# A change to a kernel

A Trainium2 kernel in raw Bass. Each change is traced through the code before it is run; then its result is given, and at the end why.

## The inputs

From the reference program:

~~~python
D_MODEL = 1024
BATCH = 1
SEQ = 256
DEPTH = 2
GRID_W = 64
CTX_LEN = 256
N_MIXERS = 2
HEAD_DIM = 64
DA_HEADS = D_MODEL // (2 * HEAD_DIM)
NA_HEADS = D_MODEL // HEAD_DIM
NA_WIN_ROWS = 8
NA_WIN_COLS = 16
D_FF = ((8 * D_MODEL + 3 * 256 - 1) // (3 * 256)) * 256
ROPE_THETA = 10000.0
Q_BLOCK = 128
EPS = 1e-6
DEPTH_2 = 1
D_CONV = D_MODEL
CONV_WIDTH = 3
MLA_HEADS = 8
QK_NOPE = 128
QK_ROPE = 64
V_HEAD = 128
Q_LORA = 256
KV_LORA = 128
MEM_LEN = 256
MEM_HEADS = 4
MEM_HEAD_DIM = D_MODEL // MEM_HEADS
N_EXPERTS = 16
EXPERT_FF = 1024
CAPACITY_FACTOR = 2
IN_COLS = 3 * D_CONV + Q_LORA + KV_LORA + QK_ROPE + 2 * D_MODEL
_drawn_inputs = setup_inputs
def setup_inputs(seed=0):
    out = dict(first_inputs(seed))
    for name, value in second_inputs(seed + 1).items():
        if name != "x":
            out[name + "_2"] = value
    return out
def setup_inputs(seed=0):
    import zlib
    import numpy as np
    out = dict(_drawn_inputs(seed))
    spreads = {}
    factors = {'norm_mix': 2.88,
     'da_lambda_q1': 4.303,
     'da_lambda_k1': 8.0,
     'da_subln': 3.575,
     'na_rpb': 8.0,
     'norm_mix_g_2': 2.962,
     'conv_b_2': 5.307,
     'q_norm_g_2': 8.0,
     'kv_norm_g_2': 8.0,
     'b_gate_2': 5.979,
     'norm_mem_g_2': 8.0,
     'norm_memkv_g_2': 8.0,
     'norm_moe_g_2': 3.894,
     'norm_final_g_2': 2.828}
    for name, (base, spread) in spreads.items():
        noise = np.random.default_rng([zlib.crc32(name.encode()), seed]).standard_normal(out[name].shape)
        drawn = base * np.exp(spread * noise) if base else spread * noise
        out[name] = __import__('jax').numpy.asarray(drawn.astype(out[name].dtype))
    for name, factor in factors.items():
        out[name] = (out[name] * factor).astype(out[name].dtype)
    return out
~~~

## The kernel

This version passes the check below. Parts that the changes do not touch are left out, as marked.

~~~python
from contextlib import ExitStack
import numpy as np
import concourse.bass as bass
from concourse import mybir
F32 = mybir.dt.float32
I32 = mybir.dt.int32
U32 = mybir.dt.uint32
ALU = mybir.AluOpType
ACT = mybir.ActivationFunctionType
AX = mybir.AxisListType
P = 128
D = 1024
KC = D // P
CTX = 256
LAT = 256
TOK = CTX + LAT
# ... lines 17 to 20 left out
HD = 64
# ... lines 22 to 29 left out
SLOTS = 8
UNIT = KC * P
EARLY = 12
WIDE = FC // 2 * P
_COLS = [("mix0", 8), ("mix1", 8), ("ffn0", 8), ("ffn1", 8), ("final", 8), ("mix2", 8), ("mem", 8), ("memkv", 8),
# ... lines 35 to 41 left out
_CONST = [("ident", 128), ("ones", 128), ("rot_a", 128), ("rot_b", 128), ("cos", LAT), ("sin", LAT), ("mask", GRID_W), ("inv", 3 * 32), ("token", 2), ("halves", 2)]
CONST, _n = {}, 0
for _name, _w in _CONST:
    CONST[_name] = (_n, _n + _w)
    _n += _w
# ... lines 47 to 55 stand in the diff
            return "used", self.u0 + (c + 1) * self.units // self.chunks
        cs, us = self.share
        if us and c % cs == cs - 1:
            return "used", self.u0 + (c // cs + 1) * us
        return "chunk", self.k0 + (c - c // cs if us else c) + 1
def plan():
# ... lines 62 to 75 stand in the diff
        *ada(1, 1),
        Stage("q1", ("wqkv1", 0), 8, 8, "A"), Stage("k1", ("wqkv1", 8), 8, 8, "A"),
        Stage("v1", ("wqkv1", 16), 8, 8, "A", share=(4, 4)),
        Stage("wo1", ("wo1", 0), 8, 8, "D"),
        *ada(1, 2),
        Stage("gu1", ("gu1", 0), 2 * FC, 2 * FC, "AD"), Stage("down1", ("down1", 0), 16, 8, "D", WIDE),
        Stage("win", ("win", 0), 27, 27, "A"), Stage("wing", ("win", 27), 16, 16, "A"),
        Stage("winr", ("win", 43), 1, 1, "A"),
        Stage("uq", ("uq", 0), 3, 12, "A", share=(4, 1)), Stage("uk", ("ukv", 0), 1, 8, "A", share=(8, 1)),
        Stage("uv", ("ukv", 1), 1, 4, "A", share=(4, 1)),
        Stage("conv", ("conv_out", 0), 8, 8, "D"), Stage("mla", ("mla_out", 0), 8, 8, "D"),
        Stage("mix", ("mix_out", 0), 8, 8, "D"),
        Stage("memq", ("memq", 0), 8, 8, "A"), Stage("memo", ("memo", 0), 8, 8, "D"),
        Stage("experts", None, 0, 0, "D"),
    ]
    Stage.readers.clear()
    unit = chunk = a = d = k = 0
    for s in stages:
        s.u0, s.c0, s.a0, s.d0, s.k0 = unit, chunk, a, d, k
        for c in range(s.chunks):
            by = s.owner[c % len(s.owner)]
            Stage.readers.append((by, (a if by == "A" else d) + c // len(s.owner) + 1))
        unit += s.units
        chunk += s.chunks
        a += {"A": s.chunks, "D": 0, "AD": s.chunks // 2}[s.owner]
        d += {"D": s.chunks, "A": 0, "AD": s.chunks // 2}[s.owner]
# ... lines 102 to 105 left out
class Steps:
    def __init__(self, eng, sem):
        self.eng, self.sem, self.n = eng, sem, 0
# ... lines 109 to 112 left out
def diffusion_moe_kernel(nc, t, out, stop=None):
    st = plan()
    ctx = ExitStack()
    with ctx:
# ... lines 117 to 120 left out
        ring = sb("ring", [P, SLOTS, WIDE])
# ... lines 122 to 125 left out
        work = sb("work", [P, 6144])
# ... lines 127 to 129 left out
        scond = sb("scond", [P, KC, 32])
# ... lines 131 to 137 left out
        ps = ctx.enter_context(nc.psum_tensor("ps", [P, 8, 512], F32))
# ... lines 139 to 141 left out
        def col(name, k=0, n=1):
            a = COL[name][0] + k
            return cols[:, a:a + n]
        ident, ones = const("ident"), const("ones")
        thirty = sb("thirty", [P, 1])
# ... lines 147 to 152 stand in the diff
        hid = big[:, 0:FC * TOK].rearrange("p (k t) -> p k t", k=FC)
        stats = work[:, 4608:5120]
        stats2 = work[:, 5120:6144].rearrange("p (b t) -> p b t", b=2)
        silu_out = work[:, 5120:6144].rearrange("p (b t) -> p b t", b=2)
        ropet = work[:, 0:2048].rearrange("p (b c t) -> p b c t", b=4, c=2)
# ... lines 158 to 162 left out
        memk = aux[:, 8192:10240].rearrange("p (c t) -> p c t", c=8)
        memv = aux[:, 10240:12288].rearrange("p (k d) -> p k d", k=2)
        x2 = xn[:, :, 0:LAT]
        h2 = hT[:, :, lat]
        memT = big[:, 0:KC * LAT].rearrange("p (k t) -> p k t", k=KC)
        sq_heads = aux[:, 0:KC * TOK].rearrange("p (k t) -> p k t", k=KC)
        E = work[:, 0:3072].rearrange("p (b c n) -> p b c n", b=3, c=2)
        PT = work[:, 3072:5120].rearrange("p (b n) -> p b n", b=4)
# ... lines 171 to 202 left out
        s_chunk = sem("chunk_computed")
        s_freeA = sem("chunk_read_by_scalar")
        s_freeD = sem("chunk_read_by_vector")
        s_grow = sem("final_weight_loaded")
        s_acopy = sem("group_sums_in_sbuf")
        s_part = sem("group_sums")
# ... lines 209 to 215 left out
        s_bc = sem("rstd_broadcast")
# ... lines 217 to 262 left out
        for n, (name, src, dst, nk, T, g, inv, m) in enumerate(norms):
# ... lines 264 to 267 left out
        MODS = [(0, 0), (0, 3), (1, 0), (1, 3)]
        def da_jobs():
            for h in range(8):
                for q in (0, 2, 1, 3):
                    n = CTX if q < 2 else TOK
                    yield dict(
# ... lines 274 to 279 left out
                        first=q == 0, evac=xn[:, h, :] if q == 3 else None, out=(0, P, TOK))
        def na_jobs():
            for h in range(HEADS):
                o, c = 64 * (h % 2), h // 2
                yield dict(
# ... lines 285 to 290 left out
                    first=h % 2 == 0, evac=xn[:, c, 0:LAT] if h % 2 else None, out=(0, P, LAT))
        def mla_jobs():
            for h in range(MLA_H):
                o = 64 * (h % 2)
                yield dict(
# ... lines 296 to 301 left out
                    first=True, evac=x2[:, h, :], out=(0, P, LAT))
        def mem_jobs():
            for h in range(MEM_H):
                yield dict(
# ... lines 306 to 311 left out
                    first=True, evac=x2[:, 2 * h:2 * h + 2, :], out=(0, P, 2 * LAT))
# ... lines 313 to 327 left out
        def _(sp):
            sp.dma_start(memT, t["memT"]).then_inc(s_mem, 16)
# ... lines 330 to 332 left out
            def stream(src, u0, off, n, width):
                full = n // SLOTS if n > 3 * SLOTS and u0 >= SLOTS else 0
                def load(i, j):
                    s = (u0 + j) % SLOTS
                    if u0 + j >= SLOTS or not isinstance(i, int):
                        sp.wait_ge(s_used, i * SLOTS + (u0 + j - SLOTS + 1))
                    sp.dma_start(ring[:, s, 0:width], src[i * SLOTS + (off + j)]).then_inc(s_land[s], 16)
                if full:
                    with sp.Fori(0, full) as i:
                        for j in range(SLOTS):
                            load(i, j)
                for j in range(full * SLOTS, n):
                    load(0, j)
            for s in st.values():
                if s.name == "memo":
# ... lines 348 to 354 stand in the diff
                    sp.dma_start(hT[:, :, lat], t["xT"]).then_inc(s_x, 16)
            u0 = st["experts"].u0
            def pair_units(i, base, pair, first):
                for part, name in enumerate(("gate", "up", "down")):
                    for j in range(16):
                        n = 16 * part + j
                        if n < first:
                            continue
                        sp.wait_ge(s_used, i * 48 + (base + n - SLOTS + 1))
                        sp.dma_start(ring[:, (base + n) % SLOTS, 0:UNIT],
                                     t[name][i * 16 + (16 * pair + KC * (j % 2) + j // 2)])\
                          .then_inc(s_land[(base + n) % SLOTS], 16)
            pair_units(0, u0 - EARLY, 0, EARLY)
            with sp.Fori(0, NE // 2 - 1) as i:
                pair_units(i, u0 - EARLY + 48, 1, 0)
# ... lines 370 to 374 left out
        def _(pool):
# ... lines 376 to 378 left out
            pool.wait_ge(s_acopy, NORM["sub"]["n"] + 1)
# ... lines 380 to 399 left out
            pool.dma_start(grow, bass.AP(t["final2"].tensor, 0, [[0, P], [1, D]])).then_inc(s_grow, 16)
        @block.tensor
        def _(pe):
            def landed(u0, i, j, per=SLOTS):
                pe.wait_ge(s_land[(u0 + j) % SLOTS], i * (16 * per // SLOTS) + 16 * ((u0 + j) // SLOTS + 1))
            def slot(u0, j):
                return (u0 + j) % SLOTS
            def banks_read(s):
                if s.a0:
                    pe.wait_ge(s_freeA, s.a0)
                if s.d0:
                    pe.wait_ge(s_freeD, s.d0)
            def bank_free(s, i, c, per=0):
                if isinstance(i, int):
                    if s.c0 + c >= 4:
                        by, n = Stage.readers[s.c0 + c - 4]
                        pe.wait_ge(s_freeA if by == "A" else s_freeD, n)
                elif s.owner == "AD":
                    base, sm = (s.a0, s_freeA) if c % 2 == 0 else (s.d0, s_freeD)
                    pe.wait_ge(sm, i * (per // 2) + (base + c // 2 - 2 + 1))
                elif s.owner == "A":
                    pe.wait_ge(s_freeA, i * per + (s.a0 + c - 3))
                else:
                    pe.wait_ge(s_freeD, i * per + (s.d0 + c - 3))
            def bank(s, c):
                return (s.c0 + c) % 4
            def computed(s, c, mm):
                if s.raises(c)[0] == "used":
                    mm.then_inc(s_used, s.share[1])
                else:
                    mm.then_inc(s_chunk, 1)
            def rows(s, rhs, T, nk=KC, per_chunk=1, ready=None):
# ... lines 432 to 438 stand in the diff
                    for k in range(kper):
                        kk = part * kper + k
                        if ready and j < per_chunk:
                            pe.wait_ge(ready[0], ready[1] + kk)
# ... lines 443 to 448 stand in the diff
                    if rest < 4:
                        banks_read(s)
# ... lines 451 to 467 stand in the diff
                s = st[f"turn{l}{g}"]
                pe.wait_ge(s_freeA, s.a0)
                bank_free(s, 0, 0)
                for c in range(4):
                    mm = pe.transpose(ps[:, bank(s, 0), c * P:(c + 1) * P], stats[:, c * P:(c + 1) * P], ident)
                computed(s, 0, mm)
            def tokens(s, lhs, ntile, after=None):
                c = 0
                for g in range(s.units // 4):
                    for j in range(4):
                        landed(s.u0, 0, 4 * g + j)
                    s0 = slot(s.u0, 4 * g)
                    for q in range(ntile):
                        bank_free(s, 0, c)
                        for k in range(KC):
                            mm = pe.matmul(ps[:, bank(s, c), 0:512], lhs(k, q),
                                           ring[:, s0:s0 + 4, k * P:(k + 1) * P], start=k == 0, stop=k == KC - 1)
                        computed(s, c, mm)
                        if after:
                            after(c)
                        c += 1
            def norm_sums(name):
                N = NORM[name]
                nk = N["nk"]
                inv = const("inv")[:, 32 * N["inv"]:32 * N["inv"] + 32]
                for k in range(nk):
                    o = 32 * (k % 4)
                    pe.wait_ge(s_sqA, N["n0"] + k + 1)
                    if name == "sub":
                        mm = pe.matmul(ps[o:o + 32, 5 + k // 4, :], inv, sq_heads[:, k, :], start=True, stop=True)
                    else:
# ... lines 499 to 505 stand in the diff
                if name == "sub":
                    for b in range(2):
                        for q in range(nt):
                            mm = pe.transpose(ps[:, 4 + 3 * b, q * P:(q + 1) * P], stats2[:, b, q * P:(q + 1) * P],
                                              ident)
# ... lines 511 to 517 stand in the diff
                norm_sums(name)
                norm_stat(name)
                norm_bc(name)
            def norm_beside(name, l, g, turn_first=False):
                ada(l, g, 0, 8)
                norm_sums(name)
                ada(l, g, 8, 12)
                norm_stat(name)
                ada(l, g, 12, 16)
                if turn_first:
                    ada_turn(l, g)
                norm_bc(name)
                if not turn_first:
                    ada_turn(l, g)
# ... lines 532 to 542 stand in the diff
                def scores(j):
                    J, bf = jobs[j], j % 2
                    if j >= 2:
                        pe.wait_ge(s_exp, j - 1)
                    for p in range(2):
                        for n, (l, r, o, w) in enumerate(J["scores"][p]):
# ... lines 549 to 551 left out
                def turn(j):
                    J, bf = jobs[j], j % 3
                    pe.wait_ge(s_prob, j + 1)
                    for g, blocks in enumerate(J["groups"]):
# ... lines 556 to 558 left out
                        for n, (p, k) in enumerate(blocks):
                            src = E[:, bf, p or 0, k * P:(k + 1) * P]
                            mm = pe.transpose(ps[:, G % 2, n * P:(n + 1) * P], src, ident)
                        mm.then_inc(s_pt, 1)
                def values(j):
                    J = jobs[j]
                    if J["first"] and J["o"] >= 2:
                        pe.wait_ge(s_osb, J["o"] - 1)
                    for g, mms in enumerate(J["pv"]):
                        G = J["g0"] + g
                        pe.wait_ge(s_ptsb, G + 1)
                        for o, m, c, v, r, w, first, last in mms:
                            mm = pe.matmul(ps[o:o + m, 2 + J["o"] % 2, c:c + w], v, PT[:, G % 4, r:r + w],
                                           start=first, stop=last)
                        mm.then_inc(s_pv, 1)
                for i in range(a, b + 3):
# ... lines 575 to 578 left out
                    if a <= i - 3 < b:
                        values(i - 3)
            def all_read(s):
                if s.a1:
                    pe.wait_ge(s_freeA, s.a1)
                if s.d1:
                    pe.wait_ge(s_freeD, s.d1)
# ... lines 586 to 589 left out
                    mm = pe.matmul(ps[:, 4 + c % 4, n * LAT:(n + 1) * LAT], rot, a, start=True, stop=True)
                mm.then_inc(s_rope, 1)
            def heads_read(name):
                pe.wait_ge(s_osb, JOBS[name][3])
            pe.wait_ge(s_small, 48)
# ... lines 595 to 617 stand in the diff
            norm_beside("sub", 0, 2)
            rows(st["wo0"], lambda k: xn[:, k, :], TOK, ready=(s_nD, NORM["sub"]["n0"] + 1))
            norm_beside("n1", 1, 0)
            rows(st["gu0"], lambda k: xn[:, k, :], TOK, ready=(s_nA, NORM["n1"]["a0"] + 1))
            rows(st["down0"], lambda k: hid[:, k, :], TOK, nk=FC, per_chunk=2, ready=(s_freeD, st["gu0"].d0 + 1))
# ... lines 623 to 625 left out
            tokens(st["v1"], lambda k, q: xn[:, k, q * P:(q + 1) * P], 4)
            all_read(st["v1"])
# ... lines 628 to 633 left out
            rows(st["down1"], lambda k: hid[:, k, 0:LAT], LAT, nk=FC, per_chunk=2, ready=(s_freeD, st["gu1"].d0 + 1))
            norm_whole("nfm")
            rows(st["win"], lambda k: x2[:, k, :], LAT, ready=(s_nD, NORM["nfm"]["n0"] + 1))
            rows(st["wing"], lambda k: x2[:, k, :], LAT)
            rows(st["winr"], lambda k: x2[:, k, :], LAT)
            norm_sums("nq")
            norm_stat("nq")
            norm_bc("nq")
# ... lines 642 to 719 left out
            u0 = st["experts"].u0
            def product(i, base, part, lhs, ahead):
                for j in range(16):
                    k, e = j // 2, j % 2
                    n = 16 * part + j
                    if n < ahead:
                        src = early[:, n, :]
                    else:
                        pe.wait_ge(s_land[(base + n) % SLOTS], i * 96 + 16 * ((base + n) // SLOTS + 1))
                        src = ring[:, (base + n) % SLOTS, :]
# ... lines 730 to 763 left out
            pair_steps(0, 0, u0 - EARLY, EARLY)
            with pe.Fori(0, NE // 2 - 1) as i:
                pair_steps(i, 1, u0 - EARLY + 48, 0)
        def chunk_ready(eng, s, i, c, per=0):
            which, n = s.raises(c)
            eng.wait_ge(s_used if which == "used" else s_chunk, i * (per * s.units // s.chunks) + n)
        def square_inputs(name, k):
# ... lines 771 to 773 left out
            return {"nmem": (s_mem, 16), "n0": (s_x, 32), "sub": (s_osb, k + 1), "nq": (s_freeA, st["winr"].a1),
                    "nkv": (s_freeA, st["winr"].a1)}[name]
        @block.scalar
        def _(act):
            steps = Steps(act, c_act)
            def squares(name, only=None):
                N = NORM[name]
                dst, T = (sq_heads, TOK) if name == "sub" else (sq, N["src"].shape[-1])
                if N["n"] and not only:
                    act.wait_ge(s_part, N["n"])
                for k in range(N["nk"]) if only is None else (only,):
                    act.wait_ge(*square_inputs(name, k))
                    ins = act.activation(dst[:, k, 0:T], N["src"][:, k, :], ACT.Square)
# ... lines 787 to 804 stand in the diff
                for k in range(KC):
                    act.wait_ge(s_nD, N["n0"] + k + 1)
                    if N["T"] == TOK:
                        act.activation(xn[:, k, 0:CTX], xn[:, k, 0:CTX], ACT.Identity,
                                       bias=mod[:, l, 8 * part + k, 0:1])
                        dst = xn[:, k, lat]
# ... lines 811 to 818 stand in the diff
                    if bias_col is not None:
                        act.activation(d, src, func, bias=bias_col(c)).then_inc(s_freeA, 1)
                    else:
                        act.activation(d, src, func, scale=scale).then_inc(s_freeA, 1)
            def silu(s, T):
                def one(i, m):
# ... lines 825 to 827 left out
                    act.activation(silu_out[:, m % 2, 0:T], ps[:, (s.c0 + 2 * m) % 4, 0:T],
                                   ACT.Silu).then_inc(s_freeA, 1)
# ... lines 830 to 834 left out
            def exps(j):
# ... lines 836 to 839 left out
                for p in range(2):
                    mm = act.activation(E[:, j % 3, p, 0:J["n"]], ps[:, 4 + 2 * bf + p, 0:J["n"]], ACT.Exp,
                                        bias=anm[:, 2 * bf + p:2 * bf + p + 1], scale=J["scale"],
                                        accum_out=asum[:, 2 * bf + p:2 * bf + p + 1])
                mm.then_inc(s_exp, 1)
            def turned(j):
                J = jobs[j]
                for g, blocks in enumerate(J["groups"]):
# ... lines 848 to 851 left out
                    act.activation(PT[:, G % 4, 0:w], ps[:, G % 2, 0:w], ACT.Copy).then_inc(s_ptsb, 1)
            def attention(name):
                a, b, _, _ = JOBS[name]
                for i in range(a, b + 2):
# ... lines 856 to 859 left out
                    if name == "da" and i - 4 >= a and jobs[i - 4]["evac"] is not None:
                        squares("sub", jobs[i - 4]["o"])
                if name == "da":
                    for h in range(jobs[b - 3]["o"], jobs[b - 1]["o"] + 1):
                        squares("sub", h)
            squares("nmem")
            act.wait_ge(s_small, 48)
# ... lines 867 to 886 stand in the diff
            squares("n1")
            group_sums("n1")
            ada_rows(1, 0)
            shift("n1")
            silu(st["gu0"], TOK)
            squares("n2")
            group_sums("n2")
            ada_rows(1, 1)
            shift("n2")
            copy_out(st["q1"], lambda c: qk[:, c, lat], scale=0.125)
            copy_out(st["k1"], lambda c: qk[:, 8 + c, :])
            copy_out(st["v1"], lambda c: vv[:, c % 4, (c // 4) * 512:(c // 4 + 1) * 512])
            attention("na")
            squares("n3")
            group_sums("n3")
            ada_rows(1, 2)
            shift("n3")
            silu(st["gu1"], LAT)
            squares("nfm")
            group_sums("nfm")
            s = st["win"]
            rest = s.units % SLOTS
            for c in range(rest):
                chunk_ready(act, s, 0, c)
                act.activation(u[:, c, :], ps[:, (s.c0 + c) % 4, 0:LAT], ACT.Copy).then_inc(s_freeA, 1)
            with act.Fori(0, s.units // SLOTS) as i:
                for c in range(rest, rest + SLOTS):
                    chunk_ready(act, s, i, c, SLOTS)
                    act.activation(big[:, bass.ds(i * (SLOTS * LAT) + c * LAT, LAT)], ps[:, (s.c0 + c) % 4, 0:LAT],
                                   ACT.Copy).then_inc(s_freeA, 1)
# ... lines 917 to 943 left out
            act.activation(xg[:, :, 0:P], ps[:, 2:4, :].rearrange("p a (k n) -> p (a k) n", k=4),
                           ACT.Copy).then_inc(s_moeA, 1)
            act.wait_ge(s_moe, 6)
            for h in range(2):
                act.activation(gT[:, 4 * h:4 * h + 4, :].rearrange("p (a g) t -> p a (g t)", a=2),
                               ps[:, 4 + 2 * h:6 + 2 * h, :], ACT.Copy).then_inc(s_moeA, 1)
            u0 = st["experts"].u0
            def pair_steps(i, pair, base):
                act.wait_ge(s_used, i * 48 + (base + 16))
                act.activation(sg, ps[:, 4, :], ACT.Silu).then_inc(s_sg, 1)
                if isinstance(i, int):
                    for k in range(KC):
                        act.wait_ge(s_moe, 7 + k)
                        act.activation(xg[:, k, P:512], ps[:, 6 + k % 2, P:512], ACT.Copy).then_inc(s_moeA, 1)
                act.wait_ge(s_hturn, i + (pair + 1))
                act.activation(hTe, ps[:, 6, :].rearrange("p (c n) -> p c n", c=4), ACT.Copy).then_inc(s_hT, 1)
                act.wait_ge(s_used, i * 48 + (base + 48))
                act.activation(ye, ps[:, 7, :], ACT.Copy).then_inc(s_ye, 1)
# ... lines 962 to 969 left out
        def _(dve):
# ... lines 971 to 974 left out
            def newton(v, y, z):
                link(dve.tensor_scalar(y.bitcast(I32), v.bitcast(I32), -0.5, float(0x5F3759DF), ALU.mult, ALU.add))
                for _ in range(3):
# ... lines 978 to 980 left out
            def rstd(name, n):
                dve.wait_ge(s_stat, NORM[name]["n"] + 1)
                v = var[:, 0:n]
                if name == "sub":
                    for b in range(2):
                        ins = dve.tensor_scalar(
                            v[:, 16 * b:16 * b + 16].rearrange("p (j q) -> p q j", j=4),
                            ps[:, 4 + 3 * b, :].rearrange("p (q j r) -> p q j r", q=4, j=4)[:, :, :, 0], EPS, None,
                            ALU.add)
                    link(ins)
                else:
# ... lines 992 to 1002 stand in the diff
                return ps[:, 6 + diags[0] % 2, 0:nt * P]
            def broadcast(r, nt):
                diagonal(r, nt)
                return spread_row(nt)
            def norm(name):
                nt = NORM[name]["T"] // P
                rstd(name, nt)
                scale(name, broadcast(rs[:, 0:nt], nt))
            def scale(name, bc):
                N = NORM[name]
                for k in range(N["nk"]):
                    src, dst = N["src"][:, k, :], N["dst"][:, k, :]
                    if N["m"] is None:
                        ins = dve.scalar_tensor_tensor(dst, src, col(N["g"], k), bc, ALU.mult, ALU.mult)
                    elif N["T"] == TOK:
                        for c, sl in enumerate((slice(0, CTX), lat)):
                            ins = dve.scalar_tensor_tensor(dst[:, sl], src[:, sl], gain[:, N["m"], k, c:c + 1],
                                                           bc[:, sl], ALU.mult, ALU.mult)
                    else:
                        ins = dve.scalar_tensor_tensor(dst, src, gain[:, N["m"], k, 1:2], bc, ALU.mult, ALU.mult)
                    ins.then_inc(s_nD, 1)
# ... lines 1024 to 1031 stand in the diff
                chunk_ready(dve, s, 0, 0)
                src = ps[:, s.c0 % 4, :].rearrange("p (c j r) -> p j c r", c=4, j=4)
                for o in range(2):
                    ins = dve.tensor_tensor(mod[:, l, 16 * g:16 * g + 16, o].rearrange("p (j c) -> p j c", j=4),
                                            src[:, :, :, o],
                                            col("ada_b", 48 * l + 16 * g, 16).rearrange("p (j c) -> p j c", j=4),
                                            ALU.add)
                ins.then_inc(s_freeD, 1)
            def gains(m, after, g):
                l, part = MODS[m]
                dve.wait_ge(s_freeD, after.d1)
                dve.scalar_tensor_tensor(gain[:, m, :, :], mod[:, l, 8 * (part + 1):8 * (part + 2), :], 1.0,
                                         col(g, 0, 8).unsqueeze(2).to_broadcast([P, 8, 2]), ALU.add,
                                         ALU.mult).then_inc(s_gain, 1)
            def gated_add(s, l, part, T):
                for c in range(KC):
                    chunk_ready(dve, s, 0, c)
                    b = (s.c0 + c) % 4
                    if T == TOK:
                        dve.scalar_tensor_tensor(hT[:, c, 0:CTX], ps[:, b, 0:CTX], mod[:, l, 8 * part + c, 0:1],
                                                 hT[:, c, 0:CTX], ALU.mult, ALU.add)
                    dve.scalar_tensor_tensor(hT[:, c, lat], ps[:, b, T - LAT:T], mod[:, l, 8 * part + c, 1:2],
# ... lines 1054 to 1059 left out
            def products(s, T):
                def one(i, m):
                    chunk_ready(dve, s, i, 2 * m + 1, 8)
                    dve.wait_ge(s_freeA, i * 4 + (s.a0 + m + 1))
                    dve.tensor_tensor(big[:, bass.ds(i * (4 * TOK) + m * TOK, T)], silu_out[:, m % 2, 0:T],
                                      ps[:, (s.c0 + 2 * m + 1) % 4, 0:T], ALU.mult).then_inc(s_freeD, 1)
# ... lines 1066 to 1079 left out
            def maxima(j):
# ... lines 1081 to 1084 left out
                dve.tensor_scalar(anm[:, 2 * bf:2 * bf + 2], m, -J["scale"], None, ALU.mult).then_inc(s_max, 1)
# ... lines 1086 to 1099 left out
            def outs(j):
                J = jobs[j]
# ... lines 1102 to 1104 left out
                src = ps[:, 2 + J["o"] % 2, 0:J["out"][2]]
                if len(J["evac"].shape) == 3:
                    src = src.rearrange("p (a t) -> p a t", a=2)
                dve.tensor_copy(J["evac"], src).then_inc(s_osb, 1)
            def attention(name):
                a, b, _, _ = JOBS[name]
# ... lines 1111 to 1117 left out
            dve.memset(thirty[:, :], 1.0 / 32)
            dve.memset(scond[:, :, :], 0.0).then_inc(s_scond, 1)
            dve.wait_ge(s_lamin, 16)
            for a in range(2):
                link(dve.tensor_tensor(small[:, 128:192], lamv[:, 2 * a, :], lamv[:, 2 * a + 1, :], ALU.mult))
                ins = dve.tensor_reduce(lams[:, a:a + 1], small[:, 128:192], AX.X, ALU.add)
                if a == 0:
# ... lines 1125 to 1141 stand in the diff
            gains(1, st["turn02"], "ffn0")
            gated_add(st["wo0"], 0, 2, TOK)
            norm("n1")
            ada(1, 0)
            gains(2, st["turn10"], "mix1")
            products(st["gu0"], TOK)
            gated_add(st["down0"], 0, 5, TOK)
            norm("n2")
            ada(1, 1)
            attention("na")
            gated_add(st["wo1"], 1, 2, LAT)
            rstd("n3", 2)
            diagonal(rs[:, 0:2], 2)
            ada(1, 2)
            gains(3, st["turn12"], "ffn1")
            dve.wait_ge(s_gain, 5)
            scale("n3", spread_row(2))
# ... lines 1159 to 1162 left out
            newton(var[:, 0:2], rs[:, 0:2], tmp[:, 0:2])
            link(dve.tensor_tensor(var[:, 2:4], rs[:, 0:2], rs[:, 0:2], ALU.mult))
# ... lines 1165 to 1170 left out
            bc = spread_row(4)
# ... lines 1172 to 1243 left out
            u0 = st["experts"].u0
# ... lines 1245 to 1270 left out
def _rope_tables(seq, first):
    f = np.float32
    if first:
        half = HD // 2
# ... lines 1275 to 1358 left out
    for n, src in (("conv_out", "w_conv_out_2"), ("mla_out", "w_mla_out_2"), ("mix_out", "w_mix_out_2"),
                   ("memq", "w_mem_q_2"), ("memkv", "w_mem_kv_2"), ("memo", "w_mem_out_2")):
        arrays[n] = _blocks(a[src][0])
    for n, src in (("gate", "w_exp_gate_2"), ("up", "w_exp_up_2"), ("down", "w_exp_down_2")):
# ... lines 1363 to 1371 left out
~~~

## The check

Each version is built for the chip and then run in the instruction-level simulator with its race detector on. The run must end, and the outputs must be finite and agree with the reference within bounds. A version can fail by a data race, a semaphore race, a deadlock, NaN or inf, wrong values, a read of memory that it has not written, or a refusal by the build. The simulator fills memory that was never written with NaN and refuses most reads of bytes that still belong to an earlier tile.

## Change 1, to the kernel above

~~~diff
--- before.py
+++ after.py
@@ -47,9 +47,10 @@
 NCONST = _n
 class Stage:
     readers = []
-    def __init__(self, name, weights, units, chunks, owner, width=UNIT, share=None):
+    def __init__(self, name, weights, units, chunks, owner, width=UNIT, share=None, beside=None):
         self.name, self.weights, self.units, self.chunks, self.owner, self.width = (
             name, weights, units, chunks, owner, width)
+        self.beside = beside
         self.share = share
     def raises(self, c):
         if self.share is None:
@@ -62,14 +63,18 @@
     def ada(l, g):
         return [Stage(f"ada{l}{g}", (f"ada{l}", 16 * g), 16, 1, "A"),
                 Stage(f"turn{l}{g}", None, 0, 1, "D", share=(1, 0))]
+    def beside(l, g):
+        return [Stage(f"ada{l}{g}", None, 0, 1, "A")]
     stages = [
-        Stage("memk", ("memkv", 0), 8, 8, "A"),
+        Stage("memk", ("memkv", 0), 24, 8, "A", beside=(0, 0)), *beside(0, 0),
         Stage("memva", ("memkv", 8), 4, 2, "A", share=(2, 4)),
-        *ada(0, 0),
+        Stage("turn00", None, 0, 1, "D", share=(1, 0)),
         Stage("memvb", ("memkv", 12), 4, 2, "A", share=(2, 4)),
-        Stage("q0", ("wqkv0", 0), 8, 8, "A"), Stage("k0", ("wqkv0", 8), 8, 8, "A"),
+        Stage("q0", ("wqkv0", 0), 24, 8, "A", beside=(0, 1)), *beside(0, 1),
+        Stage("k0", ("wqkv0", 8), 8, 8, "A"),
+        Stage("turn01", None, 0, 1, "D", share=(1, 0)),
         Stage("v0", ("wqkv0", 16), 8, 8, "A", share=(4, 4)),
-        *ada(0, 1), *ada(0, 2),
+        *ada(0, 2),
         Stage("wo0", ("wo0", 0), 8, 8, "D"),
         *ada(1, 0),
         Stage("gu0", ("gu0", 0), 2 * FC, 2 * FC, "AD"), Stage("down0", ("down0", 0), 16, 8, "D", WIDE),
@@ -147,6 +152,7 @@
         lat = slice(CTX, TOK)
         sq = work[:, 0:KC * TOK].rearrange("p (k t) -> p k t", k=KC)
         diag = work[:, 4096:4608].rearrange("p (a b) -> p a b", b=P)
+        diag2 = work[:, 5120:5632].rearrange("p (a b) -> p a b", b=P)
         var, rs, tmp = small[:, 0:32], small[:, 32:64], small[:, 64:96]
         qk = big[:, 0:16 * TOK].rearrange("p (c t) -> p c t", c=16)
         vv = big[:, 8192:12288].rearrange("p (k d) -> p k d", k=4)
@@ -348,7 +354,12 @@
                     sp.wait_ge(s_used, st["mix"].u0 + 8)
                     for j in range(EARLY):
                         sp.dma_start(early[:, j, :], t["gate"][KC * (j % 2) + j // 2]).then_inc(s_early, 16)
-                if s.units:
+                if s.beside:
+                    l, g = s.beside
+                    for j in range(s.units // 3):
+                        stream(t[s.weights[0]], s.u0 + 3 * j, s.weights[1] + j, 1, s.width)
+                        stream(t[f"ada{l}"], s.u0 + 3 * j + 1, 16 * g + 2 * j, 2, UNIT)
+                elif s.units:
                     stream(t[s.weights[0]], s.u0, s.weights[1], s.units, s.width)
                 if s.name == "memk":
                     sp.dma_start(hT[:, :, 0:CTX], t["ctxT"]).then_inc(s_x, 16)
@@ -432,7 +443,7 @@
                 kper = nk // per_chunk
                 rest = s.units % SLOTS if s.units > 3 * SLOTS else s.units
                 def unit(i, j):
-                    c, part = j // per_chunk, j % per_chunk
+                    c, part = (j // 3, 0) if s.beside else (j // per_chunk, j % per_chunk)
                     landed(s.u0, i, j)
                     if part == 0:
                         bank_free(s, i, c, SLOTS // per_chunk)
@@ -443,6 +454,11 @@
                         mm = pe.matmul(ps[:, bank(s, c), 0:T], ring[:, slot(s.u0, j), k * P:(k + 1) * P], rhs(kk),
                                        start=kk == 0, stop=kk == nk - 1)
                     mm.then_inc(s_used, 1)
+                if s.beside:
+                    for j in range(s.chunks):
+                        unit(0, 3 * j)
+                        ada(*s.beside, 2 * j, 2 * j + 2, s)
+                    return
                 for j in range(rest):
                     unit(0, j)
                 if s.units > rest:
@@ -451,17 +467,19 @@
                     with pe.Fori(0, (s.units - rest) // SLOTS) as i:
                         for j in range(SLOTS):
                             unit(i, rest + j)
-            def ada(l, g, a=0, b=16):
+            def ada(l, g, a=0, b=16, host=None):
                 s = st[f"ada{l}{g}"]
-                if a == 0:
+                if a == 0 and not host:
                     bank_free(s, 0, 0)
                 for j in range(a, b):
                     k, part = j // 2, j % 2
-                    landed(s.u0, 0, j)
+                    n = 3 * k + 1 + part if host else j
+                    first = host.u0 if host else s.u0
+                    landed(first, 0, n)
                     for half in range(2):
                         o = 64 * part + 32 * half
-                        mm = pe.matmul(ps[o:o + 32, bank(s, 0), :], scond[:, k, :],
-                                       ring[:, slot(s.u0, j), half * 512:(half + 1) * 512], start=k == 0,
+                        mm = pe.matmul(ps[o:o + 32, 7 if host else bank(s, 0), :], scond[:, k, :],
+                                       ring[:, slot(first, n), half * 512:(half + 1) * 512], start=k == 0,
                                        stop=k == KC - 1)
                     mm.then_inc(s_used, 1)
             def ada_turn(l, g):
@@ -499,7 +517,7 @@
                         mm = pe.matmul(ps[o:o + 32, 5, 0:N["T"]], inv, sq[:, k, 0:N["T"]], start=k < 4,
                                        stop=k + 4 >= nk)
                 mm.then_inc(s_part, 1)
-            def norm_stat(name):
+            def norm_stat(name, src=stats):
                 N = NORM[name]
                 nt = N["T"] // P
                 pe.wait_ge(s_acopy, N["n"] + 1)
@@ -511,7 +529,7 @@
                 else:
                     g = 32 * min(N["nk"], 4)
                     for q in range(nt):
-                        mm = pe.matmul(ps[:, 4, q:q + 1], stats[0:g, q * P:(q + 1) * P], thirty[0:g, :], start=True,
+                        mm = pe.matmul(ps[:, 4, q:q + 1], src[0:g, q * P:(q + 1) * P], thirty[0:g, :], start=True,
                                        stop=True)
                 mm.then_inc(s_stat, 1)
             def norm_whole(name):
@@ -532,11 +550,11 @@
             diags = [0]
             def norm_bc(name):
                 N = NORM[name]
-                for _ in range(KC if name == "sub" else 1):
+                for h in range(KC if name == "sub" else 1):
                     diags[0] += 1
                     b = 6 + diags[0] % 2
                     pe.wait_ge(s_diag, diags[0])
-                    pe.matmul(ps[:, b, 0:N["T"]], ones, diag[:, 0:N["T"] // P, :], start=True,
+                    pe.matmul(ps[:, b, 0:N["T"]], ones, (diag, diag2)[h % 2][:, 0:N["T"] // P, :], start=True,
                               stop=True).then_inc(s_bc, 1)
             def attention(name):
                 a, b, _, _ = JOBS[name]
@@ -595,23 +613,21 @@
             pe.wait_ge(s_scond, 2)
             norm_whole("nmem")
             rows(st["memk"], lambda k: memT[:, k, :], LAT, ready=(s_nD, NORM["nmem"]["n0"] + 1))
-            norm_sums("n0")
-            tokens(st["memva"], lambda k, q: memT[:, k, q * P:(q + 1) * P], 2)
-            norm_stat("n0")
-            ada(0, 0)
-            norm_bc("n0")
+            tokens(st["memva"], lambda k, q: memT[:, k, q * P:(q + 1) * P], 2,
+                   lambda c: norm_sums("n0") if c == 0 else None)
             ada_turn(0, 0)
-            tokens(st["memvb"], lambda k, q: memT[:, k, q * P:(q + 1) * P], 2)
+            norm_stat("n0", stats2[:, 0, :])
+            tokens(st["memvb"], lambda k, q: memT[:, k, q * P:(q + 1) * P], 2,
+                   lambda c: norm_bc("n0") if c == 0 else None)
             rows(st["q0"], lambda k: xn[:, k, :], TOK, ready=(s_nA, NORM["n0"]["a0"] + 1))
             rows(st["k0"], lambda k: xn[:, k, :], TOK)
+            ada_turn(0, 1)
             def rotate_two(c):
                 if c == 0:
                     pe.wait_ge(s_freeA, st["k0"].a1)
                 rotate(c, [qk[:, 2 * c, lat], qk[:, 2 * c + 1, lat]], const("rot_a"))
             tokens(st["v0"], lambda k, q: xn[:, k, q * P:(q + 1) * P], 4, rotate_two)
-            ada(0, 1)
-            ada_turn(0, 1)
-            all_read(st["turn01"])
+            all_read(st["v0"])
             pe.wait_ge(s_ropeD, 8)
             attention("da")
             heads_read("da")
@@ -787,18 +803,18 @@
                     if name == "nfm":
                         ins = act.activation(dst[:, k, T:2 * T], N["src"][:, k, :], ACT.Square, scale=col("final", k))
                     ins.then_inc(s_sqA, 1)
-            def group_sums(name):
+            def group_sums(name, dst=stats):
                 N = NORM[name]
                 act.wait_ge(s_part, N["n"] + 1)
                 if name == "sub":
                     act.activation(stats2, ps[:, 5:7, :], ACT.Copy).then_inc(s_acopy, 1)
                 else:
                     g = 32 * min(N["nk"], 4)
-                    act.activation(stats[0:g, 0:N["T"]], ps[0:g, 5, 0:N["T"]], ACT.Copy).then_inc(s_acopy, 1)
-            def ada_rows(l, g):
+                    act.activation(dst[0:g, 0:N["T"]], ps[0:g, 5, 0:N["T"]], ACT.Copy).then_inc(s_acopy, 1)
+            def ada_rows(l, g, bank=None):
                 s = st[f"ada{l}{g}"]
                 chunk_ready(act, s, 0, 0)
-                act.activation(stats, ps[:, s.c0 % 4, :], ACT.Copy).then_inc(s_freeA, 1)
+                act.activation(stats, ps[:, bank or s.c0 % 4, :], ACT.Copy).then_inc(s_freeA, 1)
             def shift(name):
                 N = NORM[name]
                 l, part = MODS[N["m"]]
@@ -811,8 +827,8 @@
                     else:
                         dst = xn[:, k, 0:LAT]
                     act.activation(dst, dst, ACT.Identity, bias=mod[:, l, 8 * part + k, 1:2]).then_inc(s_nA, 1)
-            def copy_out(s, dst, T=None, scale=1.0, func=ACT.Copy, bias_col=None):
-                for c in range(s.chunks):
+            def copy_out(s, dst, scale=1.0, func=ACT.Copy, bias_col=None, only=None):
+                for c in only or range(s.chunks):
                     chunk_ready(act, s, 0, c)
                     d = dst(c)
                     src = ps[:, (s.c0 + c) % 4, 0:d.shape[-1]]
@@ -867,20 +883,22 @@
             act.wait_ge(s_scond, 1)
             act.activation(scond[:, :, 0:2], cond[:, :, :], ACT.Silu).then_inc(s_scond, 1)
             group_sums("nmem")
-            squares("n0")
-            copy_out(st["memk"], lambda c: memk[:, c, :])
-            group_sums("n0")
-            copy_out(st["memva"], lambda c: memv[:, c % 2, 0:512])
-            ada_rows(0, 0)
             act.wait_ge(s_gain, 1)
             act.activation(lams[:, 2:4], lams[:, 0:2], ACT.Exp).then_inc(s_lamex, 1)
+            copy_out(st["memk"], lambda c: memk[:, c, :])
+            ada_rows(0, 0, bank=7)
+            squares("n0")
+            copy_out(st["memva"], lambda c: memv[:, c, 0:512], only=(0,))
+            group_sums("n0", stats2[:, 0, :])
+            copy_out(st["memva"], lambda c: memv[:, c, 0:512], only=(1,))
+            copy_out(st["memvb"], lambda c: memv[:, c, 512:1024], only=(0,))
             act.wait_ge(s_gain, 2)
             shift("n0")
-            copy_out(st["memvb"], lambda c: memv[:, c % 2, 512:1024])
+            copy_out(st["memvb"], lambda c: memv[:, c, 512:1024], only=(1,))
             copy_out(st["q0"], lambda c: qk[:, c, :], scale=0.125)
+            ada_rows(0, 1, bank=7)
             copy_out(st["k0"], lambda c: qk[:, 8 + c, :])
             copy_out(st["v0"], lambda c: vv[:, c % 4, (c // 4) * 512:(c // 4 + 1) * 512])
-            ada_rows(0, 1)
             attention("da")
             group_sums("sub")
             ada_rows(0, 2)
@@ -992,11 +1010,11 @@
                     link(dve.tensor_scalar(v, ps[:, 4, 0:n], EPS, None, ALU.add))
                 newton(v, rs[:, 0:n], tmp[:, 0:n])
             diags = [0]
-            def diagonal(r, nt):
-                if diags[0]:
-                    dve.wait_ge(s_bc, diags[0])
+            def diagonal(r, nt, buffer=diag, between=0):
+                if diags[0] > between:
+                    dve.wait_ge(s_bc, diags[0] - between)
                 diags[0] += 1
-                dve.tensor_tensor(diag[:, 0:nt, :], ident.unsqueeze(1).to_broadcast([P, nt, P]),
+                dve.tensor_tensor(buffer[:, 0:nt, :], ident.unsqueeze(1).to_broadcast([P, nt, P]),
                                   r.unsqueeze(2).to_broadcast([P, nt, P]), ALU.mult).then_inc(s_diag, 1)
             def spread_row(nt):
                 dve.wait_ge(s_bc, diags[0])
@@ -1024,8 +1042,12 @@
             def head_norms():
                 rstd("sub", 32)
                 link(dve.tensor_scalar(gsub, col("subln"), 1.0 - LAM_INIT, None, ALU.mult))
+                diagonal(rs[:, 0:4], 4)
                 for h in range(KC):
-                    bc = broadcast(rs[:, 4 * h:4 * h + 4], 4)
+                    bc = ps[:, 6 + diags[0] % 2, :]
+                    dve.wait_ge(s_bc, diags[0])
+                    if h + 1 < KC:
+                        diagonal(rs[:, 4 * h + 4:4 * h + 8], 4, (diag, diag2)[(h + 1) % 2], 1)
                     dve.scalar_tensor_tensor(xn[:, h, :], xn[:, h, :], gsub, bc, ALU.mult, ALU.mult).then_inc(s_nD, 1)
             def ada(l, g):
                 s = st[f"turn{l}{g}"]
@@ -1125,17 +1147,15 @@
                     link(ins)
             ins.then_inc(s_gain, 1)
             norm("nmem")
-            rstd("n0", 4)
-            bc = broadcast(rs[:, 0:4], 4)
             ada(0, 0)
             gains(0, st["turn00"], "mix0")
             dve.wait_ge(s_lamex, 1)
             link(dve.tensor_tensor(lams[:, 4:5], lams[:, 3:4], lams[:, 2:3], ALU.subtract))
             link(dve.tensor_scalar(neg_lam, lams[:, 4:5], -LAM_INIT, None, ALU.add))
             dve.wait_ge(s_gain, 2)
-            scale("n0", bc)
+            norm("n0")
+            ada(0, 1)
             rope(0, [qk[:, 2 * c:2 * c + 2, lat] for c in range(8)], const("cos"), const("sin"))
-            ada(0, 1)
             attention("da")
             head_norms()
             ada(0, 2)
~~~

### Trace

**Step 1, hunks in order.**
- Stage: new `beside` field.
- plan: memk and q0 get 24 units; ada00 and ada01 become 0-unit stages; ada00, ada01 and turn01 move.
- `diag2` = work[5120:5632].
- SP: interleaved ring loads, one weight unit then two ada units.
- PE `rows`/`ada`: hosted ada goes to bank 7.
- `norm_stat` source, and `norm_bc` alternating diag/diag2.
- PE main order: n0 sums inside memva, n0 broadcast inside memvb, turn01 after k0, `all_read(v0)`.
- ACT: `group_sums` dst, `ada_rows` bank, `copy_out` `only`, new order.
- DVE: `diagonal` buffer and distance, pipelined `head_norms`, n0 after gains, ada(0,1) before rope.

**Step 2, numbering.** Units: memk 0-23, memva 24-27, memvb 28-31, q0 32-55, k0 56-63, v0 64-71. The old total was 8+4+16+4+8+8+8+16 = 72, so later stages keep u0. Chunks: memk 0-7, ada00 8, memva 9-10, turn00 11, memvb 12-13, q0 14-21, ada01 22, k0 23-30, turn01 31, v0 32-39, ada02 40. The old plan also put ada02 at 40. `tokens` takes `ring[:, s0:s0+4]`: units 24, 28, 64 and 68 give slots 0, 4, 0, 4, so none runs off the ring.

**Step 3, ring pairing.** SP loads unit 3j from memkv block j and units 3j+1, 3j+2 from ada blocks 16g+2j, +1. PE does `unit(0, 3*j)`, then ada j=2j, 2j+1 with n = 3k+1+part and k=j. For trip 0 these are units 0, 1, 2; for trip 4, 12, 13, 14; for trip 7, 21, 22, 23. Each load from unit 8 on waits `s_used` at u-7, for example 16 for unit 23. Each unit raises it once, in order, so one load per slot is in flight. `landed` for unit 23 needs slot 7 at 16*3 = 48, its third load. Agreed.

**Step 4, readiness values.** memk chunk c returns used 3(c+1), which arrives after its two ada units: late but correct. ada00 returns 24 + 0 = 24, exactly all hosted units; ada01 returns 56. The line that advances k is left out; the printed `raises` gives unshared stages the used branch. memva chunk 0, turn00, memvb chunk 0 and turn01 raise `s_chunk` in stage order.

**Step 5, freeA order.** ACT issues memk 1-8, ada_rows(0,0) 9, memva 10-11, memvb 12-13, q0 14-21, ada_rows(0,1) 22, k0 23-30, v0 31-38. This is the reader list. Chunk 12 in bank 0 waits the reader of chunk 8 (freeA 9), which is beyond the 5 needed for chunk 4. v0 chunk 35 in bank 3 waits freeD 2, from DVE ada(0,1). If rope ran first on DVE this could bind, but ada(0,1) now precedes rope.

**Step 6, bank 7 in memk.** nmem's broadcast is diags=1, so bank 7, read by DVE `scale`. Could hosted ada overwrite it? `unit(0,0)` waits s_nD for kk 0..7 before the first ada matmul, so all eight scaled chunks are finished. Each ada quadrant is its own group, started at k=0, with no other writer of bank 7 until the end. Closed.

**Step 7, bank 7 in q0.** n0's broadcast has diags=2, so bank 6. Bank 7's last reader is ada_rows(0,0), freeA 9. PE waited freeA 11 (`s.a0` of turn00) in `ada_turn`. Rotations later write banks 4-7: `rotate_two` waits freeA 30, past ada_rows(0,1) at 22. Bank 6 was released through s_nA in q0's first unit.

**Step 8, stats.** ada_rows(0,0) writes stats after used 24; PE's nmem `norm_stat` is earlier, and matmuls complete in program order. n0's sums go to work[5120:5632], so stats survives until ada_turn(0,0). ada_rows(0,1) overwrites stats after used 56, past that transpose. All 128 rows and 512 columns of `stats2[:, 0, :]` are written (g=128, T=512) before PE reads them behind s_acopy.

**Step 9, waiting cycles at the start.** ACT waits s_gain 1, which DVE raises before `norm("nmem")`. It then copies memk, reads bank 7 and squares n0 after s_x 32; those loads follow memk's stream and need no memva result. PE computes memva chunk 0, then norm_sums, which needs only the squares. ACT copies chunk 0, then needs s_part, which PE raises next. ada_turn needs freeA 11; ACT supplies it after group_sums. norm_stat then has its s_acopy. DVE does ada(0,0), gains, the lambda steps and norm n0; PE's norm_bc waits s_diag 2 after memvb chunk 0. ACT copies that chunk before shift. Is memvb chunk 1 stuck behind the shift? PE writes it without needing the shift; bank 1 needs freeA 10. No cycle.

**Step 10, moved DVE reads.** n0's gain is covered by the wait on s_gain 2, and ACT's shift has the same wait. mod from ada(0,1) is used by gated_add after `gains(1, turn02)` waits a higher freeD. Removing `all_read(turn01)` leaves `all_read(v0)`, whose cumulative a1=38 and d1=2 cover turn01.

**Step 11, head_norms.** First diagonal: diags 3, s_bc>=2, diag. h=0: bank 7, wait s_bc 3; then diag2 after s_bc>=2, s_diag 4; multiply from bank 7. PE meanwhile writes bank 6. h=1: bank 6, wait s_bc 4; diag rewritten after s_bc>=3, s_diag 5. Can PE's fifth broadcast enter bank 7 while h=0's multiply still reads it? That multiply precedes the s_diag 5 instruction on DVE's queue; the Trainium skill page on VectorE says the next op does not start until the pipe empties, and engine increments fire at completion. h=2 rewrites diag2 after s_bc>=4. The last trip, h=7, issues none; diags is 10 on both engines. PE's h%2 choice matches.

**Step 12, diag2 against stats2.** They share work[5120:5632]. ACT writes stats2, PE transposes it, s_stat releases `rstd`, and only then is diag2 written. The sub statistics sit in banks 4 and 7; norm_bc takes bank 7 only after s_diag 3, behind DVE's rstd reads. PT ends at 5120, clear of diag2; silu_out comes much later.

**Step 13, signatures.** `copy_out` lost T; printed calls pass keywords that still exist. Calls in left-out lines cannot be checked. `memv[:, c, ...]` with c in 0,1 equals c%2. `bank or` sees 7 or None.

**Step 14, weighing.** No fault was found. The riskiest access is hosted ada in bank 7 against nmem's broadcast, closed by `pe.wait_ge(ready[0], ready[1] + kk)`. Next is bank reuse in head_norms, closed by the s_diag order. The forecast is that the version passes.

Verdict before the run: it passes the check (chance of passing: 87 in 100).

### Result

The version passed the check.

## Why change 1 passed

A near version failed with a data race:

~~~text
PsumBankConflict: PSUM bank conflict (core 0): DVE READ(ps) and the earlier PE WRITE(ps) both use PSUM bank 1, partitions 0-31, and nothing orders them: the earlier instruction is PE instruction #116 and engine DVE is only synchronized with PE instructions through #115.
Prior Instruction I-1466 :  PE Matmult wait:S[chunk_read_by_scalar]>=6 out=[dt.float32@ps_set+512:[[4096, 128], [1, 128]]] in=[dt.float32@cst_set:[[1188, 128], [1, 128]], dt.float32@work_set+4608:[[6144, 128], [1, 128]]] start_tensor_calc=True stop_tensor_calc=True is_transpose=True tile_size=(128, 128) tile_position=(0, 0) 
[cut]
~~~

From that version to this one (the hunks that bear on the fault; 5 others are left out):

~~~diff
--- before.py
+++ after.py
@@ -68,6 +68,7 @@
     stages = [
         Stage("memk", ("memkv", 0), 24, 8, "A", beside=(0, 0)), *beside(0, 0),
+        Stage("memva", ("memkv", 8), 4, 2, "A", share=(2, 4)),
         Stage("turn00", None, 0, 1, "D", share=(1, 0)),
-        Stage("memv", ("memkv", 8), 8, 4, "A", share=(2, 4)),
+        Stage("memvb", ("memkv", 12), 4, 2, "A", share=(2, 4)),
         Stage("q0", ("wqkv0", 0), 24, 8, "A", beside=(0, 1)), *beside(0, 1),
         Stage("k0", ("wqkv0", 8), 8, 8, "A"),
@@ -613,13 +614,10 @@
             norm_whole("nmem")
             rows(st["memk"], lambda k: memT[:, k, :], LAT, ready=(s_nD, NORM["nmem"]["n0"] + 1))
-            def norm_tokens(c):
-                if c == 0:
-                    ada_turn(0, 0)
-                    norm_sums("n0")
-                elif c == 1:
-                    norm_stat("n0")
-                elif c == 2:
-                    norm_bc("n0")
-            tokens(st["memv"], lambda k, q: memT[:, k, q * P:(q + 1) * P], 2, norm_tokens)
+            tokens(st["memva"], lambda k, q: memT[:, k, q * P:(q + 1) * P], 2,
+                   lambda c: norm_sums("n0") if c == 0 else None)
+            ada_turn(0, 0)
+            norm_stat("n0", stats2[:, 0, :])
+            tokens(st["memvb"], lambda k, q: memT[:, k, q * P:(q + 1) * P], 2,
+                   lambda c: norm_bc("n0") if c == 0 else None)
             rows(st["q0"], lambda k: xn[:, k, :], TOK, ready=(s_nA, NORM["n0"]["a0"] + 1))
             rows(st["k0"], lambda k: xn[:, k, :], TOK)
~~~

The easiest place to break was the shared counter `s_chunk`. `raises` turns a stage's place in the plan into a count, so PE must raise it in plan order.

Here `memva` chunk 0 raises 1 and chunk 1 raises `s_used`. Then `ada_turn(0, 0)` raises 2 and `memvb` chunk 0 raises 3. PE issues them in that order, with `ada_turn(0, 0)` between the two `tokens` calls. The lines that keep it right are the stage list `memva`, `turn00`, `memvb` and the matching PE order.

The near version listed `turn00` before `memv`, so DVE's `chunk_ready` for `turn00` expected 1. But `tokens` calls `after(c)` only after `computed(s, c, mm)`, so `memv` chunk 0 raised 1 before `ada_turn(0, 0)` ran. DVE could read the bank while the transposes were outstanding.

The message fits: `turn00` was chunk 9, bank 1. The transpose's `S[chunk_read_by_scalar]>=6` is the reader of chunk 5, and DVE was ordered only through PE #115. The printed part of the message identifies no particular DVE instruction, so the read in `ada(0, 0)` is the likely one.

The rule that decides the case comes from the code's cumulative counts. The line that advances `k` is left out, and the message bears out the reading. `group_sums("n0", stats2[:, 0, :])` also keeps `stats` intact, because the group sums now come before the turn.

The trace in hindsight. The forecast was right. Step 4 decided it with "raise `s_chunk` in stage order". That is true (1, 2, 3, then 4 for `turn01`), but it was neither counted nor ranked as a risk. Step 14 called bank 7 the riskiest access.

Step 11 overstates the skill: "the next op does not start until the pipe empties". The VectorE page adds that a next op that is not held starts earlier. The simulator accepted this bank reuse; the chip was not run.

Step 4 rests partly on a left-out line: the one that advances `k`. The pass settles that the checker finds no deadlock and no conflict in banks 6 and 7, and that the `copy_out` calls left out do not break the build.

To carry over. When stages are reordered or given callbacks under one cumulative semaphore, list the counts that the plan assigns and the order in which PE raises them. A callback that raises the semaphore after a chunk's increment must belong to a stage whose count comes after that chunk's and before the next one that PE raises.
